# A change to a kernel

A Trainium2 kernel in Tile for eight cores. Each change is traced through the code before it is run; then its result is given, and at the end why.

## The inputs

From the reference program:

~~~python
D_MODEL = 1024
BATCH = 1
SEQ = 512
DEPTH = 1
DEC_BATCH = 1
DEC_SEQ = 512
PAST_LEN = 128
HEAD_DIM = 64
MIX_WIDTH = D_MODEL
A_WIDTH = MIX_WIDTH // 2
B_WIDTH = MIX_WIDTH - A_WIDTH
A_HEADS = A_WIDTH // HEAD_DIM
A_KV_HEADS = A_HEADS // 4
A_GROUP = A_HEADS // A_KV_HEADS
B_HEADS = B_WIDTH // HEAD_DIM
Q_BLOCK = 128
GRID_W = 64
WIN_ROWS = 8
WIN_COLS = 16
ROPE_THETA = 10000.0
ROPE_AXIS_DIM = HEAD_DIM // 2
D_FF = 4 * D_MODEL
EPS = 1e-6
IN_COLS = A_WIDTH + 2 * A_KV_HEADS * HEAD_DIM + 3 * B_WIDTH
kernel_name = "hybrid_gqa_axialrope_natten_encoder"
_drawn_inputs = setup_float32
def setup_float32(seed: int = 0) -> dict:
    key = jax.random.key(0)
    ks = jax.random.split(key, 16)
    f32 = jnp.float32
    def gain(k, shape):
        return (1.0 + 0.02 * jax.random.normal(k, shape)).astype(f32)
    def weight(k, shape, fan_in):
        return (jax.random.normal(k, shape) * fan_in ** -0.5).astype(f32)
    return {
        "x_prompt": jax.random.normal(ks[0], (BATCH, SEQ, D_MODEL), f32),
        "x_sample": jax.random.normal(ks[1], (DEC_BATCH, DEC_SEQ, D_MODEL), f32),
        "norm_attn_g": gain(ks[2], (DEPTH, D_MODEL)),
        "w_in": weight(ks[3], (DEPTH, D_MODEL, IN_COLS), D_MODEL),
        "q_norm_g": gain(ks[4], (DEPTH, HEAD_DIM)),
        "k_norm_g": gain(ks[5], (DEPTH, HEAD_DIM)),
        "nat_rel_bias": (0.1 * jax.random.normal(ks[6], (DEPTH, B_HEADS, 2 * WIN_ROWS - 1, 2 * WIN_COLS - 1))).astype(f32),
        "out_norm_a_g": gain(ks[7], (DEPTH, A_WIDTH)),
        "out_norm_b_g": gain(ks[8], (DEPTH, B_WIDTH)),
        "w_out": weight(ks[9], (DEPTH, MIX_WIDTH, D_MODEL), MIX_WIDTH),
        "norm_mlp_g": gain(ks[10], (DEPTH, D_MODEL)),
        "w_up": weight(ks[11], (DEPTH, D_MODEL, D_FF), D_MODEL),
        "w_down": weight(ks[12], (DEPTH, D_FF, D_MODEL), D_FF),
        "final_norm_g": gain(ks[13], (D_MODEL,)),
    }
def setup_float32(seed=0):
    import zlib
    import numpy as np
    out = dict(_drawn_inputs(seed))
    spreads = {}
    factors = {'q_norm_g': 5.538,
     'k_norm_g': 4.674,
     'out_norm_a_g': 5.317,
     'out_norm_b_g': 5.513,
     'norm_mlp_g': 3.856,
     'final_norm_g': 2.729}
    for name, (base, spread) in spreads.items():
        noise = np.random.default_rng([zlib.crc32(name.encode()), seed]).standard_normal(out[name].shape)
        drawn = base * np.exp(spread * noise) if base else spread * noise
        out[name] = __import__('jax').numpy.asarray(drawn.astype(out[name].dtype))
    for name, factor in factors.items():
        out[name] = (out[name] * factor).astype(out[name].dtype)
    return out
def setup_inputs():
    return {k: jnp.asarray(v).astype(jnp.bfloat16) for k, v in setup_float32(0).items()}
~~~

## The kernel

This version passes the check below.

~~~python
from contextlib import ExitStack
import numpy as np
import concourse.bass as bass
from concourse import mybir
BF = mybir.dt.bfloat16
FH = mybir.dt.float16
F32 = mybir.dt.float32
ACTF = mybir.ActivationFunctionType
OP = mybir.AluOpType
AX = mybir.AxisListType
EPS = 1e-6
BIG = 1e30
GROUPS = [list(range(8))]
def input_shard_spec():
    eight = ("core_a", "core_b", "hbm")
    return {
        "nat_rel_bias": (None, eight, None, None),
        "w_up": (None, None, eight),
        "w_down": (None, eight, None),
    }
def _tables():
    p = np.arange(128)
    pos = np.zeros((128, 4, 2))
    for j in range(4):
        n = j * 128 + p
        pos[:, j, 0] = (n % 64) // 8
        pos[:, j, 1] = (n // 64) * 8 + n % 8
    fr = 10000.0 ** (-np.arange(16, dtype=np.float32) / 16)
    ang = pos[:, :, :, None] * fr
    cos = np.concatenate([np.cos(ang)] * 2, axis=2).reshape(128, 4, 64)
    sin = np.concatenate([-np.sin(ang), np.sin(ang)], axis=2).reshape(128, 4, 64)
    ident = np.eye(128)
    rev = ident[::-1]
    same = p[:, None] // 4 == p[None, :] // 4
    q = 127 - p
    qc = (q // 64) * 8 + q % 8
    delta = np.arange(32)[None, :] - qc[:, None] - 8
    ok = (delta >= -8) & (delta <= 7)
    mask = np.where(ok, 0.0, -1.0)[:, None, :].repeat(8, axis=1).reshape(128, 256)
    a = np.concatenate([ident, cos.reshape(128, 256), sin.reshape(128, 256), mask, rev, same * 1.0], axis=1)
    return np.ascontiguousarray(a.astype(np.float16))
def kernel(tc, ins, outs):
    nc = tc.nc
    T, V, S, G, SP = nc.tensor, nc.vector, nc.scalar, nc.gpsimd, nc.sync
    consts = nc.inline_tensor(_tables(), name="consts")
    relpad = nc.dram_tensor("relpad", [1, 512], BF)
    relexp = nc.dram_tensor("relexp", [16, 15, 32], BF)
    zeros = nc.inline_tensor(np.zeros((1, 64), np.uint16), name="zeros")[:, :].bitcast(BF)
    with (tc.sbuf_pool(name="sb", bufs=1) as sb, tc.sbuf_pool(name="wk", bufs=2) as wk,
          tc.psum_pool(name="ps", bufs=4) as psp):
        def ps(shape, dt=F32, tag="mm"):
            return psp.tile(shape, dt, tag=tag, name="ps_" + tag)
        def t(shape, dt, name):
            return sb.tile(shape, dt, name=name)
        hT = [t([128, 8, 8, 64], BF, f"hT{s}") for s in range(2)]
        rsT = t([8, 2, 128], F32, "rsT")
        xgT = [t([128, 8, 8, 64], BF, f"xgT{s}") for s in range(2)]
        Y = [t([128, 2, 4, 64], BF, f"Y{s}") for s in range(2)]
        mo = [[t([128, 8, 256], BF, f"mo{s}{h}") for h in range(2)] for s in range(2)]
        go = [[t([128, 8, 256], BF, f"go{s}{h}") for h in range(2)] for s in range(2)]
        cst = t([128, 256 * 3 + 128 * 3], FH, "cst")
        gin_b = t([128, 8], BF, "gin_b")
        graw = t([128, 2, 64], BF, "graw")
        x = t([128, 1024], BF, "x")
        w = t([128, 8, 3, 2, 64], BF, "w")
        trev = t([128, 8, 32], BF, "trev")
        wo = t([128, 8, 1024], BF, "wo")
        wu = t([128, 8, 512], BF, "wu")
        wd = t([128, 4, 1024], BF, "wd")
        go_b = t([128, 8], BF, "go_b")
        gm_b = t([128, 8], BF, "gm_b")
        gf = t([128, 256], BF, "gf")
        win = ins["w_in"][0].rearrange("(p kb) c -> p kb c", kb=8)
        SP.dma_start(out=cst[:], in_=consts[:, :])
        G.dma_start(out=graw[:, 0], in_=bass.AP(ins["q_norm_g"], 0, [[0, 128], [1, 64]]))
        G.dma_start(out=graw[:, 1], in_=bass.AP(ins["k_norm_g"], 0, [[0, 128], [1, 64]]))
        G.dma_start(out=gin_b[:], in_=ins["norm_attn_g"].rearrange("o (p kb) -> p (o kb)", kb=8))
        pid = nc.partition_id()
        for s, nm in ((0, "x_prompt"), (1, "x_sample")):
            src = ins[nm].rearrange("o (r c) f -> (o r) c f", r=8)[:, bass.ds(pid * 8, 8), :]
            (S if s else SP).dma_start(out=x[s * 64:(s + 1) * 64, :], in_=src)
        S.preload_act_table_set("natural_log_exp_and_others")
        def load_w(cols):
            for m, b, lo, width in cols:
                idx = pid // 4 if width == 128 else pid
                SP.dma_start(out=w[:, :, m, b, :], in_=win[:, :, lo:lo + width][:, :, bass.ds(idx * 64, 64)])
        load_w(((0, 0, 0, 512), (1, 0, 512, 128), (0, 1, 768, 512), (1, 1, 1280, 512)))
        G.dma_start(out=relpad[:, 0:8], in_=zeros[:, 0:8])
        G.dma_start(out=relpad[:, 473:512], in_=zeros[:, 0:39])
        G.dma_start(out=relpad[:, 8:473], in_=ins["nat_rel_bias"].rearrange("o h a b -> (o h) (a b)"))
        G.dma_start(out=relexp[:, :, :], in_=bass.AP(relpad, 0, [[1, 16], [31, 15], [1, 32]]))
        def late_loads(after):
            for tile, src in ((wo[:, 0:4, :], ins["w_out"][0, 0:512, :].rearrange("(r dh) o -> r dh o", dh=4)),
                              (wo[:, 4:8, :], ins["w_out"][0, 512:1024, :].rearrange("(r dh) o -> r dh o", dh=4)),
                              (wu[:], ins["w_up"][0].rearrange("(kb p) c -> p kb c", p=128)),
                              (wd[:], ins["w_down"][0].rearrange("(kb p) c -> p kb c", p=128))):
                G.tensor_copy(out=tile[0:1, 0, 0:1], in_=after)
                SP.dma_start(out=tile, in_=src)
            for m, nm in ((0, "out_norm_a_g"), (1, "out_norm_b_g")):
                G.dma_start(out=go_b[:, m * 4:m * 4 + 4], in_=ins[nm].rearrange("o (r dh) -> r (o dh)", dh=4))
            G.dma_start(out=gm_b[:], in_=ins["norm_mlp_g"].rearrange("o (kb p) -> p (o kb)", p=128), allow_slow_non_contiguous=True)
            G.dma_start(out=gf[:], in_=bass.AP(ins["final_norm_g"], 0, [[0, 32], [256, 4], [1, 256]]))
        gqk = t([128, 2, 2, 2, 16], BF, "gqk")
        def const_tile(val, name):
            c = t([128, 1], F32, name)
            V.memset(c[:], val)
            return c
        eps = const_tile(EPS, "eps")
        zero = const_tile(0.0, "zero")
        ones = t([128, 128], BF, "ones")
        V.memset(ones[:], 1.0)
        warm = t([128, 512], BF, "warm")
        V.memset(warm[:], 0.0)
        identb = t([128, 128], BF, "identb")
        identh = cst[:, 0:128]
        identf = t([128, 128], F32, "identf")
        cosc = cst[:, 128:384].rearrange("p (j d) -> p j d", j=4)
        sinc = cst[:, 384:640].rearrange("p (j d) -> p j d", j=4)
        revb = t([128, 128], BF, "revb")
        same = t([128, 128], F32, "same")
        mask = t([128, 256], F32, "mask")
        tabC = t([128, 4, 2, 64], FH, "tabC")
        tabS = t([128, 4, 2, 64], FH, "tabS")
        kz = [[t([128, 512], FH, f"kz{m}{s}") for s in range(2)] for m in range(2)]
        for m in range(2):
            for s in range(2):
                G.memset(kz[m][s][(1 - m) * 64:(2 - m) * 64, :], 0.0)
        bias_e = t([128, 2, 2, 8, 8], BF, "bias_e")
        G.memset(bias_e[:], -BIG)
        def rstd(out, ss, n, shape_bias=None):
            S.activation(out, ss, ACTF.Ln, bias=eps[0:ss.shape[0]], scale=1.0 / n)
            S.activation(out, out, ACTF.Exp, bias=(shape_bias or zero)[0:ss.shape[0]], scale=-0.5)
        cc_ctx = tc.collective(replica_groups=GROUPS, sems=26,
                               shared_outs=[a[:] for a in hT + [rsT] + xgT + Y + mo[0] + mo[1] + go[0] + go[1]])
        with cc_ctx as cc:
            sems = iter(cc.sems)
            def send(out, in_, **kw):
                sem = next(sems)
                inc = cc.remote_dma_broadcast_einops(out, in_, remote_sem=sem, **kw)
                cc.wait_inc(sem, inc, acquire=[out])
            junk = t([128, 1024], BF, "junk")
            ss0 = t([128, 1], F32, "ss0")
            rs0 = t([128, 1], F32, "rs0")
            rsmine = t([1, 2, 2, 64], F32, "rsmine")
            hmine = t([128, 8, 2, 64], BF, "hmine")
            wf = t([128, 8, 3, 2, 64], FH, "wf")
            bias_s = t([128, 8, 32], BF, "bias_s")
            ginq = t([128, 8], BF, "ginq")
            E = mybir.EngineType
            order = ExitStack()
            order.enter_context(tc.manual_schedule(engines={E.PE, E.DVE, E.Activation, E.SP}))
            if True:
                V.tensor_copy(out=identb[:], in_=identh)
                V.tensor_copy(out=identf[:], in_=identh)
                S.activation(junk[:], x[:], ACTF.Square, accum_out=ss0[:])
                wps = ps([128, 512])
                def warmup(n):
                    for _ in range(n):
                        T.matmul(wps[:], lhsT=warm[:, 0:128], rhs=warm[:], start=True, stop=True)
                warmup(8)
                tps = ps([128, 8, 128], BF, "ax")
                for kb in range(8):
                    T.transpose(tps[:, kb, :], x[:, kb::8], identb[:])
                for kh in range(2):
                    o_ = hmine[:, kh * 4:kh * 4 + 4].rearrange("p k s t -> p (k s t)")
                    i_ = tps[:, kh * 4:kh * 4 + 4, :].rearrange("p k t -> p (k t)")
                    if kh:
                        S.copy(o_, i_)
                    else:
                        V.tensor_copy(out=o_, in_=i_)
                        V.tensor_copy(out=w[0:1, 0, 2, :, 0:1], in_=hmine[0:1, 0, :, 0:1])
                load_w(((2, 0, 640, 128), (2, 1, 1792, 512)))
                rstd(rs0[:], ss0[:], 1024)
                rps = ps([1, 128], F32, "ax")
                T.matmul(rps[:], lhsT=rs0[:], rhs=identf[:], start=True, stop=True)
                V.tensor_copy(out=rsmine[:], in_=rps[:].rearrange("p (s t) -> p s t", s=2).unsqueeze(2).to_broadcast([1, 2, 2, 64]))
                warmup(14)
                V.tensor_scalar(ginq[:], gin_b[:], 0.125, None, OP.mult)
                for m, b in ((0, 0), (1, 0), (0, 1), (1, 1), (2, 0), (2, 1)):
                    src = w[:, :, m, b, :]
                    g_ = ginq if (m, b) == (0, 1) else gin_b
                    if m < 2 and b == 0:
                        for h in range(2):
                            V.tensor_tensor(out=wf[:, :, m, 0, h * 32:h * 32 + 32].rearrange("p k (a f) -> p k a f", a=2),
                                            in0=src.rearrange("p k (a h f) -> p k h a f", a=2, h=2)[:, :, h],
                                            in1=g_[:].unsqueeze(2).unsqueeze(3).to_broadcast([128, 8, 2, 16]), op=OP.mult)
                    else:
                        (G if m == 2 else V).tensor_tensor(out=wf[:, :, m, b, :], in0=src, in1=g_[:].unsqueeze(2).to_broadcast([128, 8, 64]), op=OP.mult)
                for m in range(2):
                    V.tensor_scalar(gqk[:, m], graw[:, m].rearrange("p (a h f) -> p h a f", a=2, h=2), 1.0 if m else 0.125, None, OP.mult)
                    gg = gqk[:, m].rearrange("p h a f -> p (h a f)")
                    V.tensor_tensor(out=tabC[:, :, m, :], in0=cosc,
                                    in1=gg.unsqueeze(1).to_broadcast([128, 4, 64]), op=OP.mult)
                    for h in range(2):
                        V.tensor_tensor(out=tabS[:, :, m, h * 32:h * 32 + 32],
                                        in0=sinc[:, :, h * 32:h * 32 + 32],
                                        in1=gg[:, 32 - h * 32:64 - h * 32].unsqueeze(1).to_broadcast([128, 4, 32]), op=OP.mult)
                V.tensor_copy(out=revb[:], in_=cst[:, 896:1024])
                V.tensor_copy(out=same[:], in_=cst[:, 1024:1152])
                V.tensor_scalar(mask[:], cst[:, 640:896], BIG, None, OP.mult)
            for s in range(2):
                for kh in range(2):
                    send(hT[s][:, kh * 4:kh * 4 + 4], hmine[:, kh * 4:kh * 4 + 4, s, :], repeat="R p k t -> S p k R t")
                    if s == 0 and kh == 1:
                        send(rsT[:], rsmine[:].rearrange("p s d t -> p s (d t)"), repeat="R p s t -> S (R p) s t")
            for i2 in range(2):
                SP.dma_start(out=trev[i2 * 64:(i2 + 1) * 64], in_=bass.AP(relexp, 8 * 480 * i2, [[32, 8], [480, 8], [1, 256]]))
            late_loads(hT[0][0:1, 4, 0, 0:1])
            V.tensor_tensor(out=bias_s[:].rearrange("p a b -> p (a b)"), in0=trev[:].rearrange("p a b -> p (a b)"),
                            in1=mask[:], op=OP.add)
            for lo in range(2):
                half = 1 - lo
                for blk in range(2):
                    V.tensor_copy(out=bias_e[half * 64:half * 64 + 64, lo, blk], in_=trev[half * 64:half * 64 + 64, :, 8 + blk * 8:16 + blk * 8])
            yt = [[t([128, 4, 64], BF, f"yt{s}{a}") for a in range(2)] for s in range(2)]
            yT = [[t([64, 512], BF, f"yT{s}{a}") for a in range(2)] for s in range(2)]
            qk = [t([128, 4, 2, 2, 64], FH, f"qk{s}") for s in range(2)]
            vv = [t([128, 4, 2, 66], BF, f"vv{s}") for s in range(2)]
            for s in range(2):
                G.memset(vv[s][:, :, :, 64:66], 1.0)
            qT = [t([128, 512], FH, f"qT{s}") for s in range(2)]
            qTe = [t([128, 2, 64], FH, f"qTe{s}") for s in range(2)]
            rsc = t([128, 2, 4], F32, "rsc")
            def run(g, n=100):
                for _ in range(n):
                    if next(g, 1) == 1:
                        return False
                return True
            def idle(n):
                for _ in range(n):
                    yield
            def chain(*gs):
                for g in gs:
                    yield from g
            pj = {}
            def part(s, j, lo, hi, c0, c1):
                if (s, j) not in pj:
                    pj[s, j] = ps([128, 512])
                for kb in range(lo, hi):
                    T.matmul(pj[s, j][:, c0:c1], lhsT=hT[s][:, kb, 2 * j:2 * j + 2, :].rearrange("p R t -> p (R t)"),
                             rhs=wf[:, kb].rearrange("p a b d -> p (a b d)")[:, c0:c1], start=kb == 0, stop=kb == 7)
            def evac_qk(s, j):
                S.activation(qk[s][:, j].rearrange("p a b d -> p (a b d)"), pj[s, j][:, 0:256], ACTF.Copy, scale=rsc[:, s, j:j + 1])
            def evac_v(s, j):
                V.tensor_scalar(vv[s][:, j, :, 0:64], pj[s, j][:, 256:384].rearrange("p (a d) -> p a d", a=2),
                                rsc[:, s, j:j + 1], None, OP.mult)
            def project0():
                for j in range(4):
                    part(0, j, 0, 4, 0, 256)
                rp = ps([128, 2, 8], F32, "ax")
                for s in range(2):
                    T.matmul(rp[:, s, :], lhsT=rsT[:, s, :], rhs=identf[0:8, 0:8], start=True, stop=True)
                for o in range(2):
                    V.tensor_copy(out=rsc[o * 64:o * 64 + 64], in_=rp[o * 64:o * 64 + 64, :, o::2])
                for j in range(4):
                    part(0, j, 4, 8, 0, 256)
                    evac_qk(0, j)
                    if j == 1:
                        yield
                yield
                for j in range(4):
                    part(0, j, 0, 8, 256, 384)
                    evac_v(0, j)
            def project1():
                for j in range(4):
                    part(1, j, 0, 8, 0, 384)
                    evac_qk(1, j)
                    evac_v(1, j)
                    yield
            def rope(s):
                pq = pk = None
                for jp in range(2):
                    js = slice(2 * jp, 2 * jp + 2)
                    xa = qk[s][:, js, :, 0, :]
                    sq = wk.tile([128, 2, 2, 64], BF, name="sq")
                    V.tensor_tensor(out=sq[:], in0=xa, in1=xa, op=OP.mult)
                    ss = wk.tile([128, 2, 2], F32, name="ssqk")
                    V.tensor_reduce(out=ss[:], in_=sq[:], axis=AX.X, op=OP.add)
                    rr = wk.tile([128, 2, 2], F32, name="rr")
                    rstd(rr[:], ss[:], 64)
                    t1 = wk.tile([128, 2, 2, 64], FH, name="t1")
                    t2 = wk.tile([128, 2, 2, 64], FH, name="t2")
                    V.tensor_tensor(out=t1[:], in0=xa, in1=tabC[:, js], op=OP.mult)
                    for hf in range(2):
                        V.tensor_tensor(out=t2[:, :, :, hf * 32:hf * 32 + 32], in0=xa[:, :, :, 32 - hf * 32:64 - hf * 32],
                                        in1=tabS[:, js, :, hf * 32:hf * 32 + 32], op=OP.mult)
                    V.tensor_tensor(out=t1[:], in0=t1[:], in1=t2[:], op=OP.add)
                    V.tensor_tensor(out=xa, in0=t1[:], in1=rr[:].unsqueeze(3).to_broadcast([128, 2, 2, 64]), op=OP.mult)
                    yield
                pq = ps([128, 4, 128], FH, "ax")
                pk = ps([128, 4, 128], FH, "ax")
                for j in range(4):
                    T.transpose(pk[:, j, :], qk[s][:, j, 1].rearrange("p b d -> p (b d)"), identh)
                for j in range(4):
                    T.transpose(pq[:, j, :], qk[s][:, j, 0].rearrange("p b d -> p (b d)"), identh)
                S.copy(kz[0][s][0:64, :], pk[0:64].rearrange("p j t -> p (j t)"))
                V.tensor_copy(out=qT[s][:], in_=pq[:].rearrange("p j t -> p (j t)"))
                yield
                S.copy(kz[1][s][64:128, :], pk[64:128].rearrange("p j t -> p (j t)"))
                V.tensor_copy(out=qTe[s][:], in_=pq[:].rearrange("p j (b t) -> p (j b) t", b=2)[:, ::7, :])
                yield
            class Unit:
                def __init__(u, s, a, i):
                    u.s, u.a, u.i = s, a, i
                def scores(u):
                    s, i = u.s, u.i
                    u.P = wk.tile([128, 512], FH, name="P", tag="P", bufs=4)
                    nm = wk.tile([128, 2], F32, name="nm", tag="nm", bufs=4)
                    if u.a:
                        p = ps([128, 512])
                        T.matmul(p[:], lhsT=qT[s][:, i * 128:(i + 1) * 128], rhs=kz[0][s][:], start=True, stop=True)
                        V.tensor_reduce(out=nm[:, 0:1], in_=p[:], axis=AX.X, op=OP.max, negate=True)
                        S.activation(u.P[:], p[:], ACTF.Exp, bias=nm[:, 0:1])
                        return
                    p = ps([128, 2, 256])
                    for jj in range(2):
                        j = i * 2 + jj
                        if j < 3:
                            brhs = bias_s[:].rearrange("p r (b c) -> p b r c", c=8)
                            q_ = qT[s][:, 64 + 128 * j:192 + 128 * j]
                            k_ = kz[1][s][:, 128 * j:128 * j + 256]
                        else:
                            brhs = bias_e[:].rearrange("p l b r c -> p (l b r c)")
                            q_ = qTe[s][:].rearrange("p a b -> p (a b)")
                            k_ = kz[1][s][:].rearrange("p (a b) -> p a b", b=128)[:, ::3, :]
                        T.matmul(p[:, jj, :], lhsT=revb[:], rhs=brhs, start=True, stop=False)
                        T.matmul(p[:, jj, :], lhsT=q_, rhs=k_, start=False, stop=True)
                    V.tensor_reduce(out=nm[:], in_=p[:], axis=AX.X, op=OP.max, negate=True)
                    for jj in range(2):
                        S.activation(u.P[:, jj * 256:jj * 256 + 256], p[:, jj, :], ACTF.Exp, bias=nm[:, jj:jj + 1])
                def transpose(u, act):
                    pt = ps([128, 4, 128], FH, "ax")
                    for k in range(4):
                        T.transpose(pt[:, k, :], u.P[:, k * 128:(k + 1) * 128], identh)
                    u.PT = wk.tile([128, 4, 128], FH, name="PT", tag="PT", bufs=3)
                    if act:
                        S.copy(u.PT[:], pt[:])
                    else:
                        V.tensor_copy(out=u.PT[:], in_=pt[:])
                def values(u):
                    s, i, PT = u.s, u.i, u.PT
                    y = ps([128, 2, 66], F32, "ax")
                    rc = wk.tile([128, 2], F32, name="rc", tag="rc", bufs=4)
                    if u.a:
                        for kt in range(4):
                            T.matmul(y[:, 0, 0:65], lhsT=PT[:, kt, :], rhs=vv[s][:, kt, 0, 0:65], start=kt == 0, stop=kt == 3)
                        V.reciprocal(rc[:, 0:1], y[:, 0, 64:65])
                        V.tensor_scalar(yt[s][0][:, i, :], y[:, 0, 0:64], rc[:, 0:1], None, OP.mult)
                        return
                    for jj in range(2):
                        j = i * 2 + jj
                        kts = (j, j + 1) if j < 3 else (0, 3)
                        for k in range(2):
                            T.matmul(y[:, jj, 0:65], lhsT=PT[:, jj * 2 + k, :], rhs=vv[s][:, kts[k], 1, 0:65], start=k == 0, stop=k == 1)
                    V.reciprocal(rc[:], y[:, :, 64])
                    V.tensor_tensor(out=yt[s][1][:, 2 * i:2 * i + 2, :], in0=y[:, :, 0:64],
                                    in1=rc[:].unsqueeze(2).to_broadcast([128, 2, 64]), op=OP.mult)
            def ship(s, m):
                yp = ps([64, 512], BF, "ax")
                for i in range(4):
                    if m == 0:
                        o_ = yp[:, i * 128:(i + 1) * 128]
                    elif i < 3:
                        o_ = yp[:, 64 + 128 * i:192 + 128 * i]
                    else:
                        o_ = yp[:].rearrange("p (a b) -> p a b", b=64)[:, ::7, :]
                    T.transpose(o_, yt[s][m][:, i, :], identb[:])
                S.copy(yT[s][m][:], yp[:])
                send(Y[s][:, m], yT[s][m][:].rearrange("p (S t) -> p S t", S=8),
                     rearrange="R (dl dh) S t -> S (R dl) dh t", sizes=dict(dh=4))
            def attend(s, fill, per):
                units = [Unit(s, True, i) for i in range(4)] + [Unit(s, False, i) for i in range(2)]
                for k in range(9):
                    if k < 6:
                        units[k].scores()
                    if 0 <= k - 2 < 6:
                        units[k - 2].transpose(k % 2 == 1)
                    run(fill, per)
                    if 0 <= k - 3 < 6:
                        units[k - 3].values()
                    if k in (6, 8):
                        ship(s, k // 8)
            gof = t([128, 8], F32, "gof")
            V.tensor_copy(out=gof[:], in_=go_b[:])
            gmf = t([128, 8], F32, "gmf")
            V.tensor_copy(out=gmf[:], in_=gm_b[:])
            x1mine = [t([128, 8, 64], BF, f"x1mine{s}") for s in range(2)]
            x1r = [t([128, 2, 256], BF, f"x1r{s}") for s in range(2)]
            r2 = [t([128, 2], F32, f"r2{s}") for s in range(2)]
            def wout(s):
                sq = wk.tile([128, 2, 4, 64], BF, name="sqy")
                V.tensor_tensor(out=sq[:], in0=Y[s][:], in1=Y[s][:], op=OP.mult)
                p = ps([128, 2, 64], F32, "ax")
                for m in range(2):
                    for dh in range(4):
                        T.matmul(p[:, m, :], lhsT=ones[:], rhs=sq[:, m, dh, :], start=dh == 0, stop=dh == 3)
                rb = wk.tile([128, 2, 64], F32, name="rb")
                rstd(rb[:], p[:], 512)
                Yn = wk.tile([128, 2, 4, 64], BF, name="Yn")
                for m in range(2):
                    for dh in range(4):
                        V.scalar_tensor_tensor(Yn[:, m, dh, :], Y[s][:, m, dh, :], gof[:, m * 4 + dh:m * 4 + dh + 1], rb[:, m, :],
                                               OP.mult, OP.mult)
                yield
                xg = wk.tile([128, 8, 64], BF, name="xg")
                for oh in range(2):
                    p = ps([128, 4, 64])
                    for o4 in range(4):
                        ob = oh * 4 + o4
                        T.matmul(p[:, o4, :], lhsT=x[:, ob * 128:(ob + 1) * 128], rhs=identb[:, s * 64:s * 64 + 64], start=True, stop=False)
                        for k in range(8):
                            T.matmul(p[:, o4, :], lhsT=wo[:, k, ob * 128:(ob + 1) * 128], rhs=Yn[:, k // 4, k % 4, :], start=False, stop=k == 7)
                    sl = slice(oh * 4, oh * 4 + 4)
                    V.tensor_tensor(out=xg[:, sl], in0=p[:], in1=gmf[:, sl].unsqueeze(2).to_broadcast([128, 4, 64]), op=OP.mult)
                    S.copy(x1mine[s][:, sl], p[:])
                    send(xgT[s][:, sl], xg[:, sl, :], repeat="R p k t -> S p k R t")
                    yield
            def row_sums(acc):
                p = ps([128, acc.shape[1]], F32, "ax")
                T.matmul(p[:], lhsT=same[:], rhs=acc, start=True, stop=True)
                return p
            def residual(s):
                p = ps([64, 8, 128], BF, "ax")
                for kb in range(8):
                    T.transpose(p[:, kb, :], x1mine[s][:, kb, :], identb[:])
                x1n = wk.tile([64, 1024], BF, name="x1n")
                S.copy(x1n[:], p[:].rearrange("p k f -> p (k f)"))
                for h in range(2):
                    SP.dma_start(out=x1r[s][:, h, :], in_=x1n[h * 32:h * 32 + 32, :])
                yield
                acc = wk.tile([128, 2], F32, name="acc")
                for h in range(2):
                    S.activation(junk[:, 0:256], x1r[s][:, h], ACTF.Square, accum_out=acc[:, h:h + 1])
                p = row_sums(acc[:])
                V.tensor_scalar(r2[s][:], p[:], 1.0 / 1024, EPS, OP.mult, OP.add)
                V.reciprocal(r2[s][:], r2[s][:])
                yield
            uT = [t([128, 4, 4, 8, 16], BF, f"uT{s}") for s in range(2)]
            def up(s):
                for f in range(4):
                    p = ps([128, 512])
                    for kb in range(8):
                        T.matmul(p[:], lhsT=wu[:, kb, f * 128:(f + 1) * 128], rhs=xgT[s][:, kb].rearrange("p R t -> p (R t)"), start=kb == 0, stop=kb == 7)
                    r = wk.tile([128, 512], F32, name="relu", tag="relu", bufs=2)
                    S.activation(r[:], p[:], ACTF.Relu)
                    rv = r[:].rearrange("p (R b t) -> p R b t", R=8, b=4)
                    V.tensor_tensor(out=uT[s][:, f].rearrange("p b R t -> p R b t"), in0=rv, in1=rv, op=OP.mult)
                    yield
            def down(s):
                for b in range(4):
                    dn = wk.tile([128, 4, 256], BF, name="dn", bufs=3)
                    for q in range(2):
                        p = ps([128, 512])
                        for f in range(4):
                            T.matmul(p[:], lhsT=uT[s][:, f, b].rearrange("p R t -> p (R t)"),
                                     rhs=wd[:, f, q * 512:(q + 1) * 512], start=f == 0, stop=f == 3)
                        o_ = dn[:, q * 2:q * 2 + 2, :].rearrange("p a n -> p (a n)")
                        if q:
                            S.copy(o_, p[:])
                        else:
                            V.tensor_copy(out=o_, in_=p[:])
                    lo = (b % 2) * 64
                    send(mo[s][b // 2][lo:lo + 64, :, :], dn[:], rearrange="R (S t) q n -> S (t q) R n", sizes=dict(t=16))
                    yield
            def finish(s, h):
                p = ps([128, 256], F32, "ax")
                for R in range(8):
                    T.matmul(p[:], lhsT=identb[:], rhs=mo[s][h][:, R, :], start=R == 0, stop=R == 7)
                x2 = wk.tile([128, 256], F32, name="x2")
                V.scalar_tensor_tensor(x2[:], p[:], r2[s][:, h:h + 1], x1r[s][:, h], OP.mult, OP.add)
                acc = wk.tile([128, 1], F32, name="acc2")
                S.activation(junk[:, 0:256], x2[:], ACTF.Square, accum_out=acc[:])
                pr = row_sums(acc[:])
                r3 = wk.tile([128, 1], F32, name="r3")
                rstd(r3[:], pr[:], 1024)
                fo = t([128, 256], BF, f"fo{s}{h}")
                V.scalar_tensor_tensor(fo[:], x2[:], r3[:], gf[:], OP.mult, OP.mult)
                send(go[s][h][:], fo[:], repeat="R p n -> S p R n")
                dst = outs[s][0].rearrange("(r R c) (q n) -> r (c q) R n", r=8, R=8, q=4)
                for r in range(4):
                    SP.dma_start(out=dst[h * 4 + r], in_=go[s][h][r * 32:r * 32 + 32])
            p0, p1, r0, r1 = project0(), project1(), rope(0), rope(1)
            run(p0, 1)
            run(r0, 1)
            run(p0, 1)
            run(r0, 1)
            run(p0)
            run(p1, 1)
            run(r0)
            attend(0, p1, 1)
            run(p1)
            run(r1)
            w0, w1 = wout(0), wout(1)
            u0, u1 = up(0), up(1)
            d0, d1 = down(0), down(1)
            n0, n1 = residual(0), residual(1)
            attend(1, chain(idle(3), w0, n0), 1)
            run(w0)
            run(n0)
            run(u0, 2)
            run(w1, 1)
            run(u0, 1)
            run(w1)
            run(u0)
            run(d0, 2)
            run(n1, 1)
            run(d0, 1)
            run(n1)
            run(d0)
            run(u1, 2)
            finish(0, 0)
            run(u1, 1)
            finish(0, 1)
            run(u1)
            run(d1, 3)
            finish(1, 0)
            run(d1)
            finish(1, 1)
            order.close()
~~~

## The check

Each version is built for the chip and then run in the instruction-level simulator with its race detector on. The run must end, and the outputs must be finite and agree with the reference within bounds. A version can fail by a data race, a semaphore race, a deadlock, NaN or inf, wrong values, a read of memory that it has not written, or a refusal by the build. The simulator fills memory that was never written with NaN and refuses most reads of bytes that still belong to an earlier tile. Tile gives a tile its slot at its first write; tiles of one tag take their slots in the order in which the code first writes them, while other ready work may be reordered; a deadlock over slots is found when the kernel is built.

## Change 1, to the kernel above

~~~diff
--- before.py
+++ after.py
@@ -100,6 +100,10 @@
                 G.dma_start(out=go_b[:, m * 4:m * 4 + 4], in_=ins[nm].rearrange("o (r dh) -> r (o dh)", dh=4))
             G.dma_start(out=gm_b[:], in_=ins["norm_mlp_g"].rearrange("o (kb p) -> p (o kb)", p=128), allow_slow_non_contiguous=True)
             G.dma_start(out=gf[:], in_=bass.AP(ins["final_norm_g"], 0, [[0, 32], [256, 4], [1, 256]]))
+            gof = t([128, 8], F32, "gof")
+            G.tensor_copy(out=gof[:], in_=go_b[:])
+            for kb in range(8):
+                G.tensor_scalar(wo[:, kb, :], wo[:, kb, :], gof[:, kb:kb + 1], None, OP.mult)
         gqk = t([128, 2, 2, 2, 16], BF, "gqk")
         def const_tile(val, name):
             c = t([128, 1], F32, name)
@@ -153,8 +157,8 @@
                 V.tensor_copy(out=identb[:], in_=identh)
                 V.tensor_copy(out=identf[:], in_=identh)
                 S.activation(junk[:], x[:], ACTF.Square, accum_out=ss0[:])
-                wps = ps([128, 512])
                 def warmup(n):
+                    wps = ps([128, 512])
                     for _ in range(n):
                         T.matmul(wps[:], lhsT=warm[:, 0:128], rhs=warm[:], start=True, stop=True)
                 warmup(8)
@@ -226,12 +230,6 @@
                     if next(g, 1) == 1:
                         return False
                 return True
-            def idle(n):
-                for _ in range(n):
-                    yield
-            def chain(*gs):
-                for g in gs:
-                    yield from g
             pj = {}
             def part(s, j, lo, hi, c0, c1):
                 if (s, j) not in pj:
@@ -242,6 +240,10 @@
             def evac_qk(s, j):
                 S.activation(qk[s][:, j].rearrange("p a b d -> p (a b d)"), pj[s, j][:, 0:256], ACTF.Copy, scale=rsc[:, s, j:j + 1])
             def evac_v(s, j):
+                if s == 0:
+                    S.activation(vv[s][:, j, :, 0:64], pj[s, j][:, 256:384].rearrange("p (a d) -> p a d", a=2), ACTF.Copy,
+                                 scale=rsc[:, s, j:j + 1])
+                    return
                 V.tensor_scalar(vv[s][:, j, :, 0:64], pj[s, j][:, 256:384].rearrange("p (a d) -> p a d", a=2),
                                 rsc[:, s, j:j + 1], None, OP.mult)
             def project0():
@@ -368,20 +370,19 @@
                 S.copy(yT[s][m][:], yp[:])
                 send(Y[s][:, m], yT[s][m][:].rearrange("p (S t) -> p S t", S=8),
                      rearrange="R (dl dh) S t -> S (R dl) dh t", sizes=dict(dh=4))
-            def attend(s, fill, per):
-                units = [Unit(s, True, i) for i in range(4)] + [Unit(s, False, i) for i in range(2)]
-                for k in range(9):
-                    if k < 6:
+            def attend(fill):
+                units = [Unit(s, a, i) for s in range(2) for a, n in ((True, 4), (False, 2)) for i in range(n)]
+                for k in range(15):
+                    if k < 12:
                         units[k].scores()
-                    if 0 <= k - 2 < 6:
+                    if 0 <= k - 2 < 12:
                         units[k - 2].transpose(k % 2 == 1)
-                    run(fill, per)
-                    if 0 <= k - 3 < 6:
+                    for f in fill.get(k, ()):
+                        f()
+                    if 0 <= k - 3:
                         units[k - 3].values()
-                    if k in (6, 8):
-                        ship(s, k // 8)
-            gof = t([128, 8], F32, "gof")
-            V.tensor_copy(out=gof[:], in_=go_b[:])
+                    if k in (6, 8, 12, 14):
+                        ship(k // 10, 0 if k in (6, 12) else 1)
             gmf = t([128, 8], F32, "gmf")
             V.tensor_copy(out=gmf[:], in_=gm_b[:])
             x1mine = [t([128, 8, 64], BF, f"x1mine{s}") for s in range(2)]
@@ -398,9 +399,7 @@
                 rstd(rb[:], p[:], 512)
                 Yn = wk.tile([128, 2, 4, 64], BF, name="Yn")
                 for m in range(2):
-                    for dh in range(4):
-                        V.scalar_tensor_tensor(Yn[:, m, dh, :], Y[s][:, m, dh, :], gof[:, m * 4 + dh:m * 4 + dh + 1], rb[:, m, :],
-                                               OP.mult, OP.mult)
+                    V.tensor_tensor(out=Yn[:, m], in0=Y[s][:, m], in1=rb[:, m].unsqueeze(1).to_broadcast([128, 4, 64]), op=OP.mult)
                 yield
                 xg = wk.tile([128, 8, 64], BF, name="xg")
                 for oh in range(2):
@@ -470,6 +469,7 @@
                 V.scalar_tensor_tensor(x2[:], p[:], r2[s][:, h:h + 1], x1r[s][:, h], OP.mult, OP.add)
                 acc = wk.tile([128, 1], F32, name="acc2")
                 S.activation(junk[:, 0:256], x2[:], ACTF.Square, accum_out=acc[:])
+                yield
                 pr = row_sums(acc[:])
                 r3 = wk.tile([128, 1], F32, name="r3")
                 rstd(r3[:], pr[:], 1024)
@@ -479,7 +479,18 @@
                 dst = outs[s][0].rearrange("(r R c) (q n) -> r (c q) R n", r=8, R=8, q=4)
                 for r in range(4):
                     SP.dma_start(out=dst[h * 4 + r], in_=go[s][h][r * 32:r * 32 + 32])
+                yield
             p0, p1, r0, r1 = project0(), project1(), rope(0), rope(1)
+            w0, w1 = wout(0), wout(1)
+            u0, u1 = up(0), up(1)
+            d0, d1 = down(0), down(1)
+            n0, n1 = residual(0), residual(1)
+            f = {(s, h): finish(s, h) for s in range(2) for h in range(2)}
+            def seq(*gs):
+                for g in gs:
+                    run(g, 1)
+            def go_(*gs):
+                return [lambda g=g: run(g, 1) for g in gs]
             run(p0, 1)
             run(r0, 1)
             run(p0, 1)
@@ -487,33 +498,12 @@
             run(p0)
             run(p1, 1)
             run(r0)
-            attend(0, p1, 1)
-            run(p1)
-            run(r1)
-            w0, w1 = wout(0), wout(1)
-            u0, u1 = up(0), up(1)
-            d0, d1 = down(0), down(1)
-            n0, n1 = residual(0), residual(1)
-            attend(1, chain(idle(3), w0, n0), 1)
+            w_ = [lambda: warmup(2)]
+            attend({0: go_(p1), 1: go_(p1), 2: go_(r1, p1), 3: go_(r1), 4: go_(r1), 5: go_(r1) + w_, 6: w_, 7: w_, 8: w_, 9: w_,
+                    10: go_(w0), 11: go_(w0), 12: go_(w0), 13: go_(n0) + w_, 14: w_})
             run(w0)
-            run(n0)
-            run(u0, 2)
-            run(w1, 1)
-            run(u0, 1)
-            run(w1)
-            run(u0)
-            run(d0, 2)
-            run(n1, 1)
-            run(d0, 1)
-            run(n1)
-            run(d0)
-            run(u1, 2)
-            finish(0, 0)
-            run(u1, 1)
-            finish(0, 1)
-            run(u1)
-            run(d1, 3)
-            finish(1, 0)
-            run(d1)
-            finish(1, 1)
+            seq(u0, n0, u0, w1, u0, w1, w1, u0)
+            seq(d0, n1, d0, d0, d0)
+            seq(u1, n1, f[0, 0], u1, f[0, 0], f[0, 1], u1, f[0, 1], u1)
+            seq(d1, d1, d1, f[1, 0], d1, f[1, 0], f[1, 1], f[1, 1])
             order.close()
~~~

### Trace

1. The diff in order.
   - `late_loads`: `gof` moves in, is written by `G.tensor_copy`, and eight `G.tensor_scalar` scale `wo[:, kb, :]` in place.
   - `warmup`: `wps` becomes one tile per call, PSUM tag "mm".
   - `idle` and `chain` are removed.
   - `evac_v`: for s == 0 the PSUM read moves from DVE to `S.activation`.
   - `attend`: one loop of 15 trips over 12 units, with a dict of fills and ships at 6, 8, 12, 14. The old `gof` lines go.
   - `wout`: eight `scalar_tensor_tensor` become two `tensor_tensor` without the gain.
   - `finish` becomes a generator with two yields.
   - The tail has a new order, plus `f`, `seq`, `go_` and `w_`.

2. Gain fold, values. `wo[:, 0:4]` holds rows 0..511 as `(r dh)`, so `wo[r, kb]` for kb < 4 is row 4r+kb; kb = 4..7 gives row 512+4r+kb-4. `go_b[:, m*4:m*4+4]` uses the same `(r dh)` view, so `gof[r, kb]` is that row's gain. The contraction in `wout` pairs `wo[:, k]` with `Yn[:, k // 4, k % 4, :]`. For k=0, 5 and 7 the gain falls on the same (partition, k) as before. Could it be applied twice? `Yn` is now `Y * rb` only, so once. Only the bf16 rounding moves from `Yn` to `wo`.

3. Gain fold, who writes first. `go_b` is loaded by two `G.dma_start` lines above the copy. `wo` is loaded by two SP DMAs, each after a one-element `G.tensor_copy` of `after`. The scaling follows all of these in code on the same tiles, so Tile makes RAW and WAW waits, and `wout`'s matmuls then wait for the scaling. Could Pool read a core's stale partitions? Producer and reader share partitions, and only SBUF is touched. An SBUF bf16 input with an fp32 `[128,1]` scalar and a bf16 output stays away from PSUM, which the Trainium skill closes to GpSimd. Legal.

4. Can the new Pool work close a cycle? The scaling waits for `wo`'s DMA, which waits for the one-element copy, which waits for `hT[0]`'s second half from all cores. The hT and rsT sends stand before `late_loads`, and need only `hmine` and `rsmine`. Nothing those need waits on `wo`. `G.memset(vv...)`, later in the code, depends on nothing that waits for the scaling. Which engine issues a send is not printed; even from Pool, Y sends come after work that ends. No cycle.

5. `warmup` slots. Each call takes one of 4 "mm" slots, writes it with n start/stop matmuls and has no later access, so it is released on completion. The two early calls finish before `part(0, 0..3)` takes all four slots. Those four live until `evac_v(0, j)`, and between them `rope(0)` takes no "mm" tile. `part(1,0)` comes after `run(p0)` has traced all four `evac_v`. No fifth tile is asked for early.

6. `evac_v` on ScalarE: in is PSUM `[128,2,64]` fp32, out `vv[0][:, j, :, 0:64]` bf16 in SBUF, scale `rsc[:, 0, j:j+1]`, the form `evac_qk` has. `rsc` is written by DVE in the first `p0` step, earlier in code. The ones in columns 64:66 are disjoint. The next `part(0, j+1)` writes another bank. This closes.

7. `attend`, dependencies by hand. Units 0..3 are (0,A), 4..5 (0,B), 6..9 (1,A), 10..11 (1,B). `p1` has traced j=0 before the loop; k=0 gives j=1, k=1 gives j=2, and k=2 runs r1 first, then j=3. Does r1's first step at k=2 read qk rows not yet written? It takes js 0..1, written. At k=3 it takes js 2..3, written by k=2. At k=4 it transposes and writes `kz[0][1]` and `qT[1]`; at k=5 it writes `kz[1][1]` and `qTe[1]`. Unit 6's scores come at k=6, unit 10's at k=10. `vv[1]` is complete at k=2, while unit 6's values come at k=9. Every read follows its write.

8. Ships and last trips. k=6 ships (0,0) after unit 3's values; k=8 (0,1) after unit 5; k=12 gives 12//10=1, m=0 after unit 9; k=14 (1,1) after unit 11. With k at most 14, `units[k-3]` stops at 11. w0 at k=10..12 reads `Y[0]`, sent at k=6 and 8 on every core, so no core holds back a send the others need. n0 at k=13 reads `x1mine[0]`, finished at k=12.

9. "ax" slots, the tight spot. r1's third step at k=4 takes pk, pq and holds them over a yield. Then unit 1's y is third and at k=5 unit 3's pt is fourth. r1's fourth step then reads pk and pq for the last time, before unit 2's y, the fifth. Exactly four, and the releases precede the fifth in code. No ship falls between. P of bufs 4 has at most three live units, PT of bufs 3 at most two. During w0, `p` in "ax" ends before its yield; `Yn`, `xg` are one of two each. No slot cycle, as each reused slot's last access is earlier in every engine's code order.

10. The tail. w0 has three yields, taken, then exhausted. u0 is stepped 4 times, w1 3 times with its first after `Y[1]` was shipped, n0 twice in all, d0 four times. n1's first step follows w1; its second precedes `f[0,0]`, which needs only `r2[0]` and `x1r[0]`. u1 gets 4, d1 4; `f[1,0]` starts after three d1 steps, so `mo[1][0]` (b=0,1) is sent, and `f[1,1]` after the fourth. Each f is stepped twice: the first ends at the middle yield, the second includes the send and the output DMAs. All four output parts are written.

11. `finish` across its yield holds `x2` and `acc` in two slots each, and no two finishes overlap. `junk` is rewritten only by ScalarE and never read. Sends count: 4 hT + 1 rsT + 4 Y + 4 xgT + 8 mo + 4 go = 25, within `sems=26`, each semaphore used once, so the moved order mixes no increments.

12. Names: the dict `f` at kernel scope is shadowed locally by loops in `up`, `down` and `attend`. `go_` leaves list `go` intact, and `warmup` is bound before `w_`. `gof` has no remaining reader outside `late_loads`. `rb[:, m]` is `[128,64]`, unsqueezed and broadcast to `[128,4,64]`, matching `Y[s][:, m]`.

13. Forecast: no fault was found. The riskiest new access is the in-place scaling of `wo` on GpSimd, closed by its tracked order after the DMA and before `lhsT=wo[:, k, ...]`. The exact four "ax" slots at k=4..5 come next, closed by r1's fill preceding `values()`. A pass is expected, with residual doubt over unseen builder behaviour.

Verdict before the run: it passes the check (chance of passing: 88 in 100).

### Result

The version passed the check.

## Why change 1 passed

A near version deadlocked:

~~~text
concourse.bass_interp.DeadlockException: Deadlock detected!
Tile ps_mm_339 (needed by I-340, InstMatmult from kernel.py::238) is waiting for a slot of tag 'mm' of pool 'ps' (bufs=4); all of that tag's slots are held by ps_mm_194, ps_mm_324, ps_mm_329, ps_mm_334.
If the tiles on a line above must be live at the same time, raise bufs= for their tag or give some of them another tag.
Core 0, ins I-341, InstMatmult from kernel.py::238 deadlocked waiting for instruction I-340, InstMatmult from kernel.py::238 to start in instruction I-341
Core 0, ins I-342, InstMatmult from kernel.py::238 deadlocked waiting for instruction I-341, InstMatmult from kernel.py::238 to start in instruction I-342
[cut]
~~~

From that version to this one:

~~~diff
--- before.py
+++ after.py
@@ -158,6 +158,6 @@
                 V.tensor_copy(out=identf[:], in_=identh)
                 S.activation(junk[:], x[:], ACTF.Square, accum_out=ss0[:])
-                wps = ps([128, 512])
                 def warmup(n):
+                    wps = ps([128, 512])
                     for _ in range(n):
                         T.matmul(wps[:], lhsT=warm[:, 0:128], rhs=warm[:], start=True, stop=True)
~~~

The tightest place is tag "mm" of `psp`, with `bufs=4`. `project0` opens with `for j in range(4): part(0, j, 0, 4, 0, 256)`, and each `part` makes a tile by `pj[s, j] = ps([128, 512])`. All four stay live until their `evac_v(0, j)`.

In this version `wps = ps([128, 512])` stands inside `warmup`. The calls `warmup(8)` and `warmup(14)` each make a tile whose last access is that call's own matmuls, so both slots are free again before the fourth `part` tile needs one. The later `warmup(2)` fills take fresh tiles.

In the near version one `wps` served every call. The change also adds `w_ = [lambda: warmup(2)]`, run inside `attend` up to k=14, so that single tile's last access lies far behind `project0`. The message shows the result: four tiles hold the slots, the early ps_mm_194 and the closely numbered ps_mm_324, ps_mm_329 and ps_mm_334, while ps_mm_339 waits. Line 238, counted from the hunk headers, is the `T.matmul` in `part`, and numbers five apart fit one tile and four matmuls per call. So ps_mm_194 is `wps`, the other three holders are the first three `part` tiles and ps_mm_339 is the fourth. The first matmul of the fourth `part` call precedes, on PE, the `warmup` matmuls that would release `wps`, so the wait can never end.

In the kernel before the change a single `wps` was harmless, because `warmup(14)` was its last use. The rule comes from the message and the code: a tile keeps its slot until its last access.

On a chip. No chip run of this version is shown, and a pass in the simulator leaves that open.

The trace in hindsight. The forecast was right. Step 5 decided it: one tile per call, released before the four `part(0, j)` tiles need all four slots.

Step 2 ends with a false sentence: the rounding does not move. `Yn` is still rounded to bf16, and the scaled `wo` is rounded once more. Step 9's "Exactly four" counts tiles taken, not tiles live: unit 1's `y` has its last access in `values()` at k=4, before unit 3's `pt`, so with `pk` and `pq` at most three are live there. Step 10 says that `f[0, 0]` needs only `r2[0]` and `x1r[0]`; that holds for what `residual` makes, but it also reads `mo[0][0]` and `gf`.

The other counts tested hold: 25 sends, three live P units at most. Step 5 did not trace the `warmup(2)` fills, which the near version makes the crux; the pass settles that they find slots. Step 4 left open which engine issues the sends; the pass rules out a cycle there.

To carry over. When a helper that writes a PSUM tile gains later calls, check whether the tile is made once outside it: its slot is then held to the last call, and, where `manual_schedule` fixes the engine's order as it does for PE here, the tag's live tiles in between must still fit `bufs`.
